# Two-layer transformer: four attention kinds, conditioned norms, gated feed-forward

A Trainium2 kernel in raw Bass, and a series of changes to it. Each change is traced through the code, then its result is given.

Each of two layers projects the tokens into `proj`, runs two attention groups ("A" and "B", then "C" and "D"), and applies a gated feed-forward in two halves. Weight slots pass through the two `raw` buffers; the scalar engine cuts a high part `whi`, the vector engine the remainder `wlo`, and the tensor engine forms each product with three matmuls in PSUM. For attention the pool scales head columns by `rs` or copies them into `jn`, the tensor engine transposes them, and the scalar engine moves the result out. The vector engine adds tables and takes row maxima, and the scalar engine takes exponentials. Counting semaphores order everything, and the `*_FREE` constants pre-load some of them so that the first uses of a buffer pass.

## The inputs

The reference program's inputs, by name, type and shape:

~~~text
x: float32 [1, 512, 1024]
c: float32 [1, 1024]
ada_w: float32 [2, 1024, 6144]
ada_b: float32 [2, 6144]
mix_norm_g: float32 [2, 1024]
ffn_norm_g: float32 [2, 1024]
ab_w_in: float32 [1, 1024, 2304]
ab_w_out: float32 [1, 1024, 1024]
a_q_norm: float32 [1, 64]
a_k_norm: float32 [1, 64]
a_sink: float32 [1, 8]
b_q_norm: float32 [1, 64]
b_k_norm: float32 [1, 64]
b_rel_bias: float32 [1, 8, 513]
cd_w_in: float32 [1, 1024, 2508]
cd_w_out: float32 [1, 1024, 1024]
c_q_norm: float32 [1, 64]
c_k_norm: float32 [1, 64]
c_forget_bias: float32 [1, 8]
d_q_norm: float32 [1, 64]
d_k_norm: float32 [1, 64]
ffn_w_gate_up: float32 [2, 1024, 5632]
ffn_w_down: float32 [2, 2816, 1024]
~~~

## The kernel

This version passes the check below. Parts that the changes do not touch are left out, as marked.

~~~python
from contextlib import ExitStack
import numpy as np
import concourse.bass as bass
from concourse import mybir
F32 = mybir.dt.float32
F32R = mybir.dt.float32r
BF16 = mybir.dt.bfloat16
I32 = mybir.dt.int32
ALU = mybir.AluOpType
ACT = mybir.ActivationFunctionType
AX = mybir.AxisListType
P = 128
D = 1024
S = 512
KC = D // P
TT = S // P
HD = 64
CHUNK = 64
FF = 2816
FT = FF // P
HALF = (12, 10)
AB_IN, CD_IN = 2304, 2508
IN_W = (AB_IN, CD_IN)
IN_SLOTS = (9, 10)
SLOT_BASE = (0, IN_SLOTS[0] + 4 + FT + 16)
REL = 256
RELW = 640
BIG = 1e30
OUT_OF_REACH = -1e38
TAKEN = -3.4e38
TOPK = 128
EPS = 1e-6
QA, KA, VA, QB, KB, VB = 0, 512, 640, 768, 1280, 1792
QC, KCOL, VC, FC, QD, KD, VD, QI, KI, WI = 0, 512, 1024, 1536, 1544, 2056, 2120, 2184, 2440, 2504
NORMED = (((QA, 10, 0), (QB, 16, 10)), ((QC, 16, 0), (QD, 9, 16)))
NSTAT = 26
class Group:
    def __init__(self, index, kind, qcol, qstat, kcol, kstat, vcol, qgain, kgain):
        self.index, self.kind = index, kind
        self.qcol, self.qstat, self.kcol, self.kstat = qcol, qstat, kcol, kstat
        self.vcol, self.qgain, self.kgain = vcol, qgain, kgain
        self.pair_keys = kind != "D"
GROUPS = (Group(0, "A", QA, 0, KA, 8, VA, 8, 9), Group(1, "B", QB, 10, KB, 18, VB, 10, 11),
          Group(2, "C", QC, 0, KCOL, 8, VC, 12, 13), Group(3, "D", QD, 16, KD, 24, VD, 14, 15))
JOB_BASE = (0, 8, 16, 24)
D_FIXED = 4
PAIRS = 4
UNITS_PER_PAIR = 2 * TT
W_FREE, RAW_FREE, ADA_FREE, ACC_FREE, PEV_FREE = 2, 2, 8, 2, 4
JOB_FREE, JEV_FREE, SC_FREE, SDV_FREE, PT_FREE, PTE_FREE, PV_FREE, O_FREE = 2, 2, 16, 2, 4, 2, 4, 2
GA_FREE, GHI_FREE, GLO_FREE = 2, 2, 2
def build_program(nc, x, c, ada_w, ada_b, mix_norm_g, ffn_norm_g, ab_w_in, ab_w_out, a_q_norm,
                  a_k_norm, a_sink, b_q_norm, b_k_norm, b_rel_bias, cd_w_in, cd_w_out,
                  c_q_norm, c_k_norm, c_forget_bias, d_q_norm, d_k_norm, ffn_w_gate_up,
                  ffn_w_down, out):
    ctx = ExitStack()
    with ctx:
        arena = nc.alloc_sbuf_tensor("arena", [P, 52000], F32)
        del arena
        base = [16640]
        def at(name, shape, dt=F32, offset=None):
            size = int(np.prod(shape[1:])) * (2 if dt == BF16 else 4)
            if offset is None:
                offset = base[0]
                base[0] += (size + 63) // 64 * 64
            t = nc.alloc_sbuf_tensor_at(name, shape, dt, offset=offset)
            return t, offset
        def sb(name, shape, dt=F32, offset=None):
            return at(name, shape, dt, offset)[0]
        xT = sb("xT", [P, KC, S])
        raw = [sb(f"raw{i}", [P, 2048]) for i in range(2)]
# ... lines 72 to 86 left out
        U = base[0]
# ... lines 88 to 91 left out
        TRI = sb("TRI", [P, 896], offset=U + TT * CD_IN * 4)
        SEL = sb("SEL", [8, 8, P], offset=U + TT * CD_IN * 4 + 3584)
# ... lines 94 to 97 left out
        DS_OFF = (0, 128, 384, 768)
        Ssb, Ssb_at = at("Ssb", [P, 4, 520])
        sq = [sb(f"sq{i}", [P, S]) for i in range(2)]
        tmp = [sb(f"tmp{i}", [P, S]) for i in range(2)]
        AD = sb("AD", [P, S])
        AW = sb("AW", [P, 256])
# ... lines 104 to 117 left out
        coef = sb("coef", [P, 4, 8])
        snk = sb("snk", [P, 8])
        fb = sb("fb", [P, 8])
        slopes = sb("slopes", [P, 8])
        ssq = sb("ssq", [P, TT, NSTAT])
        rt = sb("rt", [P, TT, NSTAT])
        rs = sb("rs", [P, TT, NSTAT])
        nt1 = sb("nt1", [P, TT, NSTAT])
        nms = sb("nms", [P, TT])
        nsr = sb("nsr", [P, TT])
        nrs = sb("nrs", [P, TT])
        nnt = sb("nnt", [P, TT])
        epsc = sb("epsc", [P, 1])
        zt = sb("zt", [P, TT, 8])
        za = sb("za", [P, TT, 8])
        ze = sb("ze", [P, TT, 8])
        wis = sb("wis", [P, TT, 4])
        nm = sb("nm", [P, 4])
        scr4 = sb("scr4", [P, 4])
        rsum = [sb(f"rsum{i}", [P, TT, 2]) for i in range(2)]
        rinv = [sb(f"rinv{i}", [P, TT, 2]) for i in range(2)]
        top8 = [sb(f"top8{i}", [P, 8]) for i in range(2)]
        assert base[0] <= 229000, base[0]
        psum = [ctx.enter_context(nc.psum_tensor(f"bank{i}", [P, 512], F32)) for i in range(8)]
        rel_scratch = nc.dram_tensor("rel_scratch", (8, RELW), F32, kind="Internal").ap()
        def sem(name):
            return ctx.enter_context(nc.semaphore(name))
        def sem(name):
            return ctx.enter_context(nc.semaphore(name))
        small_in = sem("small_in")
        x_in = sem("x_in")
        raw_in = [sem("raw_in0"), sem("raw_in1")]
        ada_in = [sem("ada_in0"), sem("ada_in1")]
        rel_in = sem("rel_in")
        rel_rev = sem("rel_rev")
        rel_out = sem("rel_out")
        bt_in = sem("bt_in")
        bt_ok = sem("bt_ok")
        y_out = sem("y_out")
        consts = sem("consts")
        tables = sem("tables")
        w_hi = sem("w_hi")
# ... lines 160 to 182 left out
        st_rt = sem("st_rt")
        st_ok = sem("st_ok")
        job_go = sem("job_go")
        job_in = sem("job_in")
        job_mm = sem("job_mm")
# ... lines 188 to 204 left out
        ix_ac = sem("ix_ac")
        tk = sem("tk")
        sel_done = sem("sel_done")
        ot_mm = sem("ot_mm")
        ot_hi = sem("ot_hi")
        ot_lo = sem("ot_lo")
        sink_in = sem("sink_in")
        o_rcp = sem("o_rcp")
        y_half = sem("y_half")
# ... lines 214 to 221 left out
        OUT_BASE = [SLOT_BASE[l] + IN_SLOTS[l] for l in range(2)]
        GU_BASE = [[OUT_BASE[l] + 4, OUT_BASE[l] + 4 + HALF[0] + 8] for l in range(2)]
        DN_BASE = [[GU_BASE[l][0] + HALF[0], GU_BASE[l][1] + HALF[1]] for l in range(2)]
        N_SMALL = 6 + 1 + 16 + 2
        IN_BASE = (0, IN_SLOTS[0])
        ALL_EV = [4 * (IN_BASE[l] + IN_SLOTS[l]) + PEV_FREE for l in range(2)]
        def in_width(l, j):
            return min(256, IN_W[l] - 256 * j)
        def slot_width(l, stage, half=0, j=0):
            if stage == "in":
                return KC * in_width(l, j)
            return HALF[half] * P if stage == "down" else 2048
        block = ctx.enter_context(nc.Block())
        @block.sync
        def _(sp):
# ... lines 237 to 241 left out
            for l in range(2):
# ... lines 243 to 246 left out
                sp.dma_start(rows1[112 + 8 * l:120 + 8 * l, :],
                             ffn_norm_g[l].rearrange("(r f) -> r f", f=P)).then_inc(small_in, 16)
            sp.dma_start(snk[:, :], a_sink.partition_broadcast(P)[:, 0, :]).then_inc(small_in, 16)
            sp.dma_start(fb[:, :], c_forget_bias.partition_broadcast(P)[:, 0, :])\
                .then_inc(small_in, 16)
# ... lines 252 to 254 left out
            def load(n, parity, dst_src):
                sp.wait_ge(w_lo, n + 1)
                for dst, src in dst_src:
                    sp.dma_start(dst, src).then_inc(raw_in[parity], 16)
            def in_slot(l, col, width, parity):
                dst = raw[parity][:, 0:KC * width].rearrange("p (k c) -> p k c", k=KC)
                src = w_in[l].rearrange("(k p) c -> p k c", p=P)
                return [(dst[:, 4 * a:4 * a + 4, :], src[:, 4 * a:4 * a + 4, bass.ds(col, width)])
                        for a in range(2)]
            def out_slot(l, i, parity):
                dst = raw[parity][:, :].rearrange("p (k c) -> p k c", k=KC)
                src = w_out[l].rearrange("(k p) c -> p k c", p=P)
                return [(dst[:, 4 * a:4 * a + 4, :],
                         src[:, 4 * a:4 * a + 4, 256 * i:256 * i + 256]) for a in range(2)]
            def gu_slot(l, col, parity):
                dst = raw[parity][:, :].rearrange("p (h k c) -> p h k c", h=2, k=KC)
                src = ffn_w_gate_up[l].rearrange("(k p) c -> p k c", p=P)
                return [(dst[:, h], src[:, :, bass.ds(col + FF * h, P)]) for h in range(2)]
            def down_slot(l, half, col, parity):
                n_k = HALF[half]
                row = P * HALF[0] * half
                dst = raw[parity][:, 0:n_k * P].rearrange("p (k c) -> p k c", k=n_k)
                src = ffn_w_down[l, row:row + P * n_k, :].rearrange("(k p) c -> p k c", p=P)
                m = n_k // 2
                return [(dst[:, a * m:a * m + m, :], src[:, a * m:a * m + m, bass.ds(col, P)])
                        for a in range(2)]
            for l in range(2):
# ... lines 282 to 290 left out
                if l == 0:
# ... lines 292 to 294 left out
                    sp.wait_ge(ac_step, 12 * 8 + ADA_FREE)
                    sp.dma_start(toep[:, :, :], bass.AP(tensor=rel_scratch.tensor, offset=0,
                                                        ap=[[1, P], [RELW, 8], [1, S]]))\
                        .then_inc(bt_in, 16)
# ... lines 299 to 320 left out
        def _(pool):
            n_const = [0]
            def step(ins):
                n_const[0] += 1
                ins.then_inc(consts, 1)
                pool.wait_ge(consts, n_const[0])
            def ada_load(l, a, col, half):
                pool.wait_ge(ac_step, a * 4 + 4)
                src = ada_w[l].rearrange("(k p) c -> p k c", p=P)
                pool.dma_start(ada[half][:, :, :],
                               src[:, 4 * half:4 * half + 4, bass.ds(col, 512)])\
                    .then_inc(ada_in[half], 16)
            for a in range(2):
# ... lines 334 to 339 left out
            step(nc.gpsimd.memset(epsc[:, :], EPS))
            step(nc.gpsimd.iota(adi[:, :], pattern=[[-1, S]], base=S - P, channel_multiplier=1))
            for a in range(2, 8):
                ada_load(0, a, 512 * (a // 2), a % 2)
            for h in range(8):
                step(nc.gpsimd.memset(slopes[:, h:h + 1], -2.0 ** (-(h + 1))))
            step(nc.gpsimd.memset(maskb[:, :], 0.0))
            step(nc.gpsimd.affine_select(out=maskb[:, :], in_=maskb[:, :], compare_op=ALU.is_ge,
                                         fill=-BIG, base=0, pattern=[[-1, P]],
                                         channel_multiplier=1))
            step(nc.gpsimd.tensor_copy(identb[:, :], ident[:, :]))
            with pool.Fori(0, 8) as i:
                for half in range(2):
                    ada_load(0, i * 2 + (8 + half), i * 512 + 2048, half)
            def scaled(n, parity, l, col, stat, doubled):
                pool.wait_ge(job_mm, n + 1)
                pool.sem_inc(job_go, 1)
                for h in range(2):
                    dh = 0 if doubled else h
                    ins = nc.gpsimd.tensor_tensor(
                        jn[parity][:, :, HD * h:HD * h + HD],
                        proj[l][:, :, bass.ds(col + HD * dh, HD)],
                        rs[:, :, bass.ds(stat + dh, 1)].to_broadcast([P, TT, HD]), ALU.mult)
                ins.then_inc(job_in, 1)
            def copied(n, parity, cols):
                pool.wait_ge(job_mm, n + 1)
                for h in range(2):
                    ins = nc.gpsimd.tensor_copy(jn[parity][:, :, HD * h:HD * h + HD],
                                                proj[1][:, :, cols[h]:cols[h] + HD])
                ins.then_inc(job_in, 1)
            for l in range(2):
                pool.wait_ge(p_ev, ALL_EV[l])
                pool.wait_ge(st_ok, l + 1)
                for g in GROUPS[2 * l:2 * l + 2]:
                    jb = JOB_BASE[g.index]
                    if g.kind == "D":
                        scaled(jb, 0, l, g.kcol, g.kstat, True)
                        copied(jb + 1, 1, (KI, KI))
                        for k in range(2):
                            copied(jb + 2 + k, k, (QI + P * k, QI + P * k + HD))
                        with pool.Fori(0, 2) as i:
                            for pp in range(2):
                                scaled(i * 2 + (jb + D_FIXED + pp), pp, l,
                                       i * 256 + (g.qcol + P * pp), i * 4 + (g.qstat + 2 * pp),
                                       False)
                        continue
                    with pool.Fori(0, 2) as i:
                        for pp in range(2):
                            scaled(i * 4 + (jb + 2 * pp), 0, l, i * 256 + (g.qcol + P * pp),
                                   i * 4 + (g.qstat + 2 * pp), False)
                            if g.kind == "A":
                                scaled(i * 4 + (jb + 2 * pp + 1), 1, l, i * HD + g.kcol,
                                       i + g.kstat, True)
                            else:
                                scaled(i * 4 + (jb + 2 * pp + 1), 1, l,
                                       i * 256 + (g.kcol + P * pp), i * 4 + (g.kstat + 2 * pp),
                                       False)
                if l == 0:
                    pool.wait_ge(bt_ok, 1)
                    with pool.Fori(0, 12) as i:
                        for half in range(2):
                            ada_load(1, i * 2 + (24 + half), i * 512, half)
                    pool.wait_ge(x_done, 8 + 24)
                    step(nc.gpsimd.memset(TRI[:, 0:384], 0.0))
                    step(nc.gpsimd.memset(TRI[:, 384:896], 1.0))
                    step(nc.gpsimd.affine_select(out=TRI[:, 384:512], in_=TRI[:, 384:512],
                                                 compare_op=ALU.is_ge, fill=0.0, base=0,
                                                 pattern=[[1, P]], channel_multiplier=-1))
                    step(nc.gpsimd.memset(SEL[:, :, :], 0.0))
                    step(nc.gpsimd.affine_select(out=SEL[:, :, :], in_=SEL[:, :, :],
                                                 compare_op=ALU.not_equal, fill=1.0, base=0,
                                                 pattern=[[-1, 8], [0, P]],
                                                 channel_multiplier=1))
        N_CONST0 = 5 + 8 + 3
        N_CONST1 = N_CONST0 + 5
        @block.scalar
        def _(act):
            act.sem_inc(p_ev, PEV_FREE)
            act.sem_inc(job_ev, JEV_FREE)
            act.sem_inc(pt_ev, PTE_FREE)
            act.sem_inc(g_hi, GHI_FREE)
            def cut_hi(n, b, landed, width):
                act.wait_ge(raw_in[b], landed)
                act.wait_ge(w_used, n + 1)
                nc.scalar.activation(whi[b][:, 0:width], raw[b][:, 0:width], ACT.Copy)\
                    .then_inc(w_hi, 1)
            def landed(n):
                return 32 * (n // 2 + 1)
            def square(q, b, x_ap, x_count):
                act.wait_ge(x_done, x_count)
                act.wait_ge(ss_mm, q)
                nc.scalar.activation(sq[b][:, :], x_ap, ACT.Square).then_inc(q_sq, 1)
            def norm_h(nn, shift, l):
                act.wait_ge(ss_mm, 8 * nn + 8 + 1)
                nc.scalar.activation(nsr[:, :], psum[6][:, 0:TT], ACT.Sqrt, bias=epsc[:, 0:1],
                                     scale=1.0 / D).then_inc(n_rt, 1)
                for k in range(KC):
                    act.wait_ge(h_t, 8 * nn + k + 1)
                    nc.scalar.activation(hhi[:, k, :], tmp[k % 2][:, :], ACT.Identity,
                                         bias=mods[:, l, shift + k:shift + k + 1])\
                        .then_inc(h_hi, 1)
            def in_out(l, s, j, t, width, col):
                if t < 3:
                    act.wait_ge(p_mm, s * 3 + (t + 1))
                else:
                    act.wait_ge(w_used, s + (SLOT_BASE[l] - IN_BASE[l] + 1 + W_FREE))
                nc.scalar.activation(proj[l][:, t, bass.ds(col, width)],
                                     psum[t][:, 0:width], ACT.Copy).then_inc(p_ev, 1)
            act.wait_ge(consts, 4)
            act.wait_ge(cols_d, 2)
            nc.scalar.activation(cond[:, :], cols2[:, 0:8], ACT.Silu).then_inc(cond_ok, 1)
# ... lines 451 to 453 left out
            for l in range(2):
# ... lines 455 to 494 left out
                def turned(n, parity, dst, gain):
                    act.wait_ge(job_mm, n + (1 + JOB_FREE))
                    nc.scalar.activation(dst, psum[5 + parity][:, :], ACT.Copy,
                                         scale=gain).then_inc(job_ev, 1)
                for g in GROUPS[2 * l:2 * l + 2]:
# ... lines 500 to 514 left out
                    def jobs(i, pp):
                        act.wait_ge(sc_mm, i * 16 + 8 * (4 * g.index + pp + 1))
                        q_gain = qg8[:, g.qgain:g.qgain + 1]
                        if g.kind == "D":
                            turned(i * 2 + (jb + D_FIXED + pp), pp, qT[pp][:, :], q_gain)
                        else:
                            turned(i * 4 + (jb + 2 * pp), 0, qT[pp][:, :], q_gain)
                            turned(i * 4 + (jb + 2 * pp + 1), 1, kT[pp][:, :],
                                   cols2[:, g.kgain:g.kgain + 1])
                    def width(t):
                        if g.kind == "A":
                            return P * min(t + 1, 2)
                        return P * (t + 1)
                    def exps(i, u):
                        t, h, pp = u % 8 // 2, u % 2, u // 8
                        w = width(t) + (g.kind == "A")
                        if u % 8 == 0:
                            act.wait_ge(o_done, i * 2 + (4 * g.index + pp + 1))
                        act.wait_ge(sc_mx, i * 16 + (ub + u + 1))
                        nc.scalar.activation(Ssb[:, u % 4, 0:w], Ssb[:, u % 4, 0:w], ACT.Exp,
                                             bias=nm[:, u % 4:u % 4 + 1],
                                             accum_out=rsum[pp][:, t, h:h + 1]).then_inc(sc_ex, 1)
                    def probs_out(i, u):
                        w = width(u % 8 // 2)
                        act.wait_ge(pt_mm, i * 16 + (ub + u + 1 + PT_FREE))
                        act.wait_ge(pv_mm, i * 16 + (ub + u + 1))
                        nc.scalar.activation(PTs[:, u % 4, 0:w], psum[2 + u % 2][:, 0:w],
                                             ACT.Copy).then_inc(pt_ev, 1)
# ... lines 543 to 562 left out
                for half in range(2):
                    nh, n0, f0 = HALF[half], GU_BASE[l][half], FT * l + HALF[0] * half
                    def hidden(n, f, b, out_ap):
                        act.wait_ge(w_used, n + (1 + W_FREE))
                        act.wait_ge(g_a, f + 1)
                        nc.scalar.activation(sq[b][:, :], psum[2 * b][:, :], ACT.Silu)\
                            .then_inc(g_si, 1)
                        act.wait_ge(g_a, f + (1 + GA_FREE))
                        nc.scalar.activation(out_ap, tmp[b][:, :], ACT.Copy).then_inc(g_hi, 1)
                    with act.Fori(0, nh // 2 - 1) as pair_of_slots:
                        i = pair_of_slots * 2
                        for j in range(2):
                            b = (n0 + j + 1) % 2
                            cut_hi(i + (n0 + j + 1), b, i * 16 + landed(n0 + j + 1), 2048)
                            hidden(i + (n0 + j), i + (f0 + j), j,
                                   acthi[:, bass.ds(i + j, 1), :])
                    for j in (nh - 2, nh - 1):
                        nxt = 2048 if j < nh - 1 else nh * P
# ... lines 581 to 583 left out
                    with act.Fori(0, 3) as pair_of_slots:
                        i = pair_of_slots * 2
                        for j in range(2):
                            b = (n0 + j + 1) % 2
                            cut_hi(i + (n0 + j + 1), b, i * 16 + landed(n0 + j + 1), nh * P)
                            if half == 1 and l == 0:
                                square(i + (16 * l + 16 + j), j, xT[:, bass.ds(i + j, 1), :],
                                       i + (24 * l + 24 + j + 1))
                    for j in (6, 7):
# ... lines 593 to 604 left out
        def _(dve):
            dve.sem_inc(w_lo, RAW_FREE)
            dve.sem_inc(ac_step, ADA_FREE)
            dve.sem_inc(sc_dv, SDV_FREE)
            dve.sem_inc(o_done, O_FREE)
            dve.sem_inc(g_a, GA_FREE)
            dve.sem_inc(g_lo, GLO_FREE)
            links = [0]
            def link(ins):
                links[0] += 1
                ins.then_inc(dchain, 1)
                dve.wait_ge(dchain, links[0])
            def cut_lo(n, b, width):
                dve.wait_ge(w_hi, n + 1)
                nc.vector.tensor_tensor(wlo[b][:, 0:width], raw[b][:, 0:width],
                                        whi[b][:, 0:width], ALU.subtract).then_inc(w_lo, 1)
# ... lines 621 to 635 left out
            def take_mods(l, lo, hi, panels):
                dve.wait_ge(acc_used, panels + ACC_FREE)
                link(nc.vector.tensor_tensor(mods[:, l, lo:hi], psum[7][:, lo:hi],
                                             cols1[:, 48 * l + lo:48 * l + hi], ALU.add))
            def take_coef(nn, l, scale, gain):
                link(nc.vector.scalar_tensor_tensor(
                    out=coef[:, nn, :], in0=mods[:, l, scale:scale + 8], scalar=1.0,
                    in1=cols1[:, gain:gain + 8], op0=ALU.add, op1=ALU.mult))
            def inverse(out_ap, root, mean, t1):
                link(nc.vector.reciprocal(out_ap, root))
                link(nc.vector.tensor_tensor(t1, out_ap, out_ap, ALU.mult))
                link(nc.vector.tensor_tensor(t1, t1, mean, ALU.mult))
                link(nc.vector.tensor_scalar(t1, t1, -0.5, 1.5, ALU.mult, ALU.add))
                return nc.vector.tensor_tensor(out_ap, out_ap, t1, ALU.mult)
            def norm_h(nn, l, shift):
                dve.wait_ge(n_rt, nn + 1)
# ... lines 652 to 659 left out
                def lo(k):
                    dve.wait_ge(h_hi, 8 * nn + k + 1)
                    nc.vector.scalar_tensor_tensor(
                        out=hlo[:, k, :], in0=tmp[k % 2][:, :],
                        scalar=mods[:, l, shift + k:shift + k + 1], in1=hhi[:, k, :],
                        op0=ALU.add, op1=ALU.subtract).then_inc(h_lo, 1)
                for k in range(KC):
                    if k >= 2:
                        dve.wait_ge(h_lo, 8 * nn + k - 1)
                    nc.vector.scalar_tensor_tensor(
                        out=tmp[k % 2][:, :], in0=xT[:, k, :], scalar=coef[:, nn, k:k + 1],
                        in1=psum[5][:, :], op0=ALU.mult, op1=ALU.mult).then_inc(h_t, 1)
                    if k:
                        lo(k - 1)
                lo(KC - 1)
            for r, (dst, n) in enumerate(((cols1, P), (cols2, 16))):
                dve.wait_ge(rows_t, 2)
                nc.vector.tensor_copy(dst[:, :], psum[5][:, P * r:P * r + n]).then_inc(cols_d, 1)
            dve.wait_ge(cols_d, 2)
            link(nc.vector.tensor_scalar(qg8[:, :], cols2[:, :], HD ** -0.5, None, ALU.mult))
            for k in range(KC):
                dve.wait_ge(xt_mm, k + 1)
                nc.vector.tensor_copy(xT[:, k, :], psum[k % 2][:, :]).then_inc(x_done, 1)
            dve.wait_ge(consts, 5)
            nc.vector.scalar_tensor_tensor(out=AD[:, :], in0=adi[:, :], scalar=-1.0,
                                           in1=adi[:, :], op0=ALU.mult, op1=ALU.max)\
                .then_inc(tables, 1)
            dve.wait_ge(tables, 1)
            link(nc.vector.memset(AD[0:CHUNK, 448:512], BIG))
            link(nc.vector.tensor_copy(AW[:, :], AD[:, 256:512]))
            link(nc.vector.memset(AW[0:CHUNK, 0:64], BIG))
            link(nc.vector.memset(AW[CHUNK:P, 0:128], BIG))
            dve.wait_ge(rel_in, 16)
            nc.vector.tensor_copy(relv[:, 384:RELW], relv[:, 383:384].to_broadcast([8, 256]))\
                .then_inc(rel_rev, 1)
            dve.wait_ge(cond_ok, 1)
            for panel in range(4):
                ada_panel(panel, 16 * (panel + 1), panel % 2)
            take_mods(0, 0, 16, 4)
            take_coef(0, 0, 8, 96)
            cut_lo(0, 0, 2048)
            for l in range(2):
# ... lines 702 to 726 left out
                inverse(rs[:, :, 0:nst], rt[:, :, 0:nst], ssq[:, :, 0:nst],
                        nt1[:, :, 0:nst]).then_inc(st_ok, 1)
                if l == 0:
                    dve.wait_ge(bt_in, 16)
                    link(nc.vector.tensor_copy(BT[:, :, :], toep[:, :, ::-1]))
                    nc.vector.memset(BT[0:CHUNK, :, S - CHUNK:S], -BIG).then_inc(bt_ok, 1)
                    dve.wait_ge(bt_ok, 1)
                else:
                    link(nc.vector.tensor_tensor(
                        zt[:, :, :], proj[1][:, :, FC:FC + 8],
                        fb[:, :].unsqueeze(1).to_broadcast([P, TT, 8]), ALU.add))
                    nc.vector.scalar_tensor_tensor(out=za[:, :, :], in0=zt[:, :, :], scalar=-1.0,
                                                   in1=zt[:, :, :], op0=ALU.mult, op1=ALU.max)\
                        .then_inc(fg_z, 1)
                    link(nc.vector.tensor_scalar(zt[:, :, :], zt[:, :, :], 0.0, None, ALU.min))
# ... lines 742 to 747 left out
                for g in GROUPS[2 * l:2 * l + 2]:
                    ub = 32 * g.index
                    if g.kind == "D":
                        for t in range(1, TT):
                            w = P * (t + 1)
                            row = dsel[:, DS_OFF[t]:DS_OFF[t] + w]
                            for h in range(4):
                                v = 4 * (t - 1) + h
                                dve.wait_ge(ix_rl, v + 1)
                                by = wis[:, t, h:h + 1]
                                if h == 0:
                                    ins = nc.vector.tensor_scalar(row, sq[h % 2][:, 0:w], by, 0.0,
                                                                  ALU.mult, ALU.add)
                                else:
                                    dve.wait_ge(ix_ac, v)
                                    ins = nc.vector.scalar_tensor_tensor(
                                        out=row, in0=sq[h % 2][:, 0:w], scalar=by, in1=row,
                                        op0=ALU.mult, op1=ALU.add)
                                ins.then_inc(ix_ac, 1)
                        dve.wait_ge(ix_ac, 12)
                        for t in range(1, TT):
                            w = P * (t + 1)
                            row = dsel[:, DS_OFF[t]:DS_OFF[t] + w]
                            link(nc.vector.memset(
                                dsel[0:CHUNK, DS_OFF[t] + w - 64:DS_OFF[t] + w], OUT_OF_REACH))
                            for q in range(TOPK // 8):
                                s = TOPK // 8 * 2 * (t - 1) + 2 * q
                                nc.vector.max(top8[0][:, :], row).then_inc(tk, 1)
                                dve.wait_ge(tk, s + 1)
                                nc.vector.match_replace(row, top8[0][:, :], row, TAKEN)\
                                    .then_inc(tk, 1)
                                dve.wait_ge(tk, s + 2)
                            link(nc.vector.tensor_scalar(row, row, 2 * OUT_OF_REACH, BIG,
                                                         ALU.is_gt, ALU.mult))
                            link(nc.vector.tensor_tensor(row, row, AD[:, S - w:S], ALU.add))
                        link(nc.vector.tensor_copy(dsel[:, 0:P], AD[:, S - P:S]))
                    def unit(i, u):
                        t, h, pp = u % 8 // 2, u % 2, u // 8
                        w = P * (min(t + 1, 2) if g.kind == "A" else t + 1)
                        dve.wait_ge(sc_mm, i * 16 + (ub + u + 1 + SC_FREE))
                        dve.wait_ge(pt_mm, i * 16 + (ub + u + 1))
                        head = i * 4 + (2 * pp + h)
                        if g.kind == "A":
                            table, by = AW[:, 256 - w:256], slopes[:, bass.ds(head, 1)]
                        elif g.kind == "B":
                            table, by = BT[:, bass.ds(head, 1), S - w:S], 1.0
                        elif g.kind == "C":
                            table, by = nck[:, bass.ds(head, 1), 0:w], 1.0
                        else:
                            table = dsel[:, DS_OFF[t]:DS_OFF[t] + w]
                            by = slopes[:, bass.ds(head, 1)]
                        s_out = Ssb[:, u % 4, 0:w]
                        if g.kind in "AD":
                            nc.vector.scalar_tensor_tensor(
                                out=s_out, in0=table, scalar=by, in1=psum[u % 2][:, 0:w],
                                op0=ALU.mult, op1=ALU.add).then_inc(sc_dv, 1)
                        else:
                            nc.vector.tensor_tensor(s_out, psum[u % 2][:, 0:w],
                                                    table if g.kind == "A" else
                                                    table.rearrange("p a w -> p (a w)"),
                                                    ALU.add).then_inc(sc_dv, 1)
                        if g.kind == "A":
                            link_sink = nc.vector.tensor_copy(Ssb[:, u % 4, w:w + 1],
                                                              snk[:, bass.ds(head, 1)])
                            link_sink.then_inc(sink_in, 1)
                            dve.wait_ge(sink_in, i * 16 + (ub + u + 1))
                            w += 1
                        dve.wait_ge(sc_dv, i * 16 + (ub + u + 1 + SDV_FREE))
                        nc.vector.tensor_reduce(nm[:, u % 4:u % 4 + 1], Ssb[:, u % 4, 0:w],
                                                AX.X, ALU.max, negate=True).then_inc(sc_mx, 1)
                    def normalise(i, pp):
                        pair = i * 2 + (4 * g.index + pp)
                        dve.wait_ge(pv_mm, i * 16 + (ub + 8 * pp + 8 + PV_FREE))
                        nc.vector.reciprocal(rinv[pp][:, :, :], rsum[pp][:, :, :])\
                            .then_inc(o_rcp, 1)
                        dve.wait_ge(o_rcp, pair + 1)
                        bank = psum[4 if pp == 0 else 7]
                        src = bank[:, :].rearrange("p (t c) -> p t c", t=TT)
                        for h in range(2):
                            ins = nc.vector.tensor_tensor(
                                proj[l][:, :, bass.ds(i * 256 + (g.qcol + P * pp + HD * h), HD)],
                                src[:, :, HD * h:HD * h + HD],
                                rinv[pp][:, :, h:h + 1].to_broadcast([P, TT, HD]), ALU.mult)
# ... lines 831 to 841 left out
                def add_chunk(bank, gate, m, x_ap):
                    nc.vector.scalar_tensor_tensor(
                        out=x_ap, in0=psum[bank][:, :], scalar=mods[:, l, bass.ds(gate + m, 1)]
                        if not isinstance(m, int) else mods[:, l, gate + m:gate + m + 1],
                        in1=x_ap, op0=ALU.mult, op1=ALU.add).then_inc(x_done, 1)
# ... lines 847 to 854 left out
                for half in range(2):
                    nh, n0, f0 = HALF[half], GU_BASE[l][half], FT * l + HALF[0] * half
                    def hidden(n, f, b, hi_ap, lo_ap):
                        dve.wait_ge(g_si, f + 1)
                        dve.wait_ge(g_hi, f + 1)
                        dve.wait_ge(g_lo, f + 1)
                        nc.vector.tensor_tensor(tmp[b][:, :], sq[b][:, :], psum[2 * b + 1][:, :],
                                                ALU.mult).then_inc(g_a, 1)
                        dve.wait_ge(g_hi, f + (1 + GHI_FREE))
                        nc.vector.tensor_tensor(lo_ap, tmp[b][:, :], hi_ap, ALU.subtract)\
                            .then_inc(g_lo, 1)
                    with dve.Fori(0, nh // 2 - 1) as pair_of_slots:
                        i = pair_of_slots * 2
                        for j in range(2):
# ... lines 869 to 871 left out
                            hidden(i + (n0 + j), i + (f0 + j), j,
                                   acthi[:, bass.ds(i + j, 1), :], actlo[:, bass.ds(i + j, 1), :])
                    for j in (nh - 2, nh - 1):
                        cut_lo(n0 + j + 1, (n0 + j + 1) % 2, 2048 if j < nh - 1 else nh * P)
# ... lines 876 to 883 left out
                    with dve.Fori(0, 3) as pair_of_slots:
                        i = pair_of_slots * 2
                        for j in range(2):
                            cut_lo(i + (n0 + j + 1), (n0 + j + 1) % 2, nh * P)
                            dve.wait_ge(w_used, i + (n0 + j + 1 + W_FREE))
                            add_chunk(4 + j, 40, i + j, xT[:, bass.ds(i + j, 1), :])
                    for j in (6, 7):
                        if not (l == 1 and half == 1 and j == 7):
# ... lines 892 to 895 left out
        def _(pe):
            pe.sem_inc(w_used, W_FREE)
            pe.sem_inc(acc_used, ACC_FREE)
            pe.sem_inc(job_mm, JOB_FREE)
            pe.sem_inc(sc_mm, SC_FREE)
            pe.sem_inc(pt_mm, PT_FREE)
            pe.sem_inc(pv_mm, PV_FREE)
            pe.sem_inc(ss_mm, 1)
            def three(dst, a_hi, a_lo, b_hi, b_lo, first, last):
                nc.tensor.matmul(dst, a_hi, b_hi, start=first, stop=False)
                nc.tensor.matmul(dst, a_hi, b_lo, start=False, stop=False)
                return nc.tensor.matmul(dst, a_lo, b_hi, start=False, stop=last)
            def sum_squares(q, b, first, last):
                pe.wait_ge(q_sq, q + 1)
                for t in range(TT):
                    ins = nc.tensor.matmul(psum[6][:, t:t + 1], sq[b][:, P * t:P * t + P],
                                           ones[:, 0:1], start=first and t == 0, stop=last,
                                           skip_group_check=True)
                ins.then_inc(ss_mm, 1)
            def spread(nn):
                pe.wait_ge(n_dg, nn + 1)
                for t in range(TT):
                    ins = nc.tensor.matmul(psum[5][:, P * t:P * t + P], ones[:, :], diag[:, t, :],
                                           start=True, stop=True)
                ins.then_inc(n_bc, 1)
            def mods_mm(panel, b, col):
                pe.wait_ge(ac_step, panel * 8 + (8 + ADA_FREE))
                for j in range(4):
                    ins = nc.tensor.matmul(psum[7][:, bass.ds(col + j, 1)],
                                           acc[b][:, P * j:P * j + P], ones[:, 0:1],
                                           start=True, stop=True)
                ins.then_inc(acc_used, 1)
            pe.wait_ge(consts, 3)
            pe.wait_ge(small_in, 16 * N_SMALL)
            nc.tensor.transpose(psum[5][:, 0:P], rows1[:, :], ident[:, :]).then_inc(rows_t, 1)
# ... lines 931 to 944 left out
            for l in range(2):
# ... lines 946 to 949 left out
                def project(n, s, j, width):
                    b = (n0 + j) % 2
                    pe.wait_ge(w_lo, n + (1 + RAW_FREE))
                    for t in range(TT):
                        pe.wait_ge(p_ev, s * 4 + (t + 1))
                        for k in range(KC):
                            tok = slice(P * t, P * t + P)
                            cols = slice(k * width, k * width + width)
                            ins = three(psum[t][:, 0:width], hhi[:, k, tok],
                                        hlo[:, k, tok], whi[b][:, cols], wlo[b][:, cols],
                                        k == 0, k == KC - 1)
                        ins.then_inc(p_mm if t < 3 else w_used, 1)
# ... lines 962 to 969 left out
                if l == 1:
                    pe.wait_ge(consts, N_CONST1)
                    pe.wait_ge(fg_n, 1)
                    pe.wait_ge(p_ev, ALL_EV[1])
# ... lines 974 to 985 left out
                if l == 0:
                    pe.wait_ge(mods_done, 1)
                pe.wait_ge(consts, N_CONST0)
                for g in GROUPS[2 * l:2 * l + 2]:
                    jb, ub = JOB_BASE[g.index], 32 * g.index
                    def turn(n, parity):
                        pe.wait_ge(job_in, n + 1)
                        pe.wait_ge(job_ev, n + 1)
                        for t in range(TT):
                            ins = nc.tensor.transpose(psum[5 + parity][:, P * t:P * t + P],
                                                      jn[parity][:, t, :], ident[:, :])
                        ins.then_inc(job_mm, 1)
# ... lines 998 to 1013 left out
                    def jobs(i, pp):
                        if g.kind == "D":
                            turn(i * 2 + (jb + D_FIXED + pp), pp)
                        else:
                            for q in range(2):
                                turn(i * 4 + (jb + 2 * pp + q), q)
                    def scores(i, u):
# ... lines 1021 to 1027 left out
                        rows = slice(HD * h, HD * h + HD)
                        first = max(t - 1, 0) if g.kind == "A" else 0
                        w = P * (t + 1 - first)
                        keys = kfix[rows, 0, :] if g.kind == "D" else kT[pp][rows, :]
# ... lines 1032 to 1045 left out
                    def turn_probs(i, u):
                        t = u % 8 // 2
                        pe.wait_ge(sc_ex, i * 16 + (ub + u + 1))
                        pe.wait_ge(pt_ev, i * 16 + (ub + u + 1))
                        for k in range(min(t + 1, 2) if g.kind == "A" else t + 1):
                            ins = nc.tensor.transpose(psum[2 + u % 2][:, P * k:P * k + P],
                                                      Ssb[:, u % 4, P * k:P * k + P], ident[:, :])
                        ins.then_inc(pt_mm, 1)
                    def values(i, u):
# ... lines 1055 to 1097 left out
                def chunk(bank, b, nk, cols, hi, lo):
                    for k in range(nk):
                        a = cols(k)
                        ins = three(psum[bank][:, :], whi[b][:, a:a + P], wlo[b][:, a:a + P],
                                    hi[:, k, :], lo[:, k, :], k == 0, k == nk - 1)
                    return ins
# ... lines 1104 to 1119 left out
                    def gate_up(n, f, b, j):
                        pe.wait_ge(w_lo, n + (1 + RAW_FREE))
                        pe.wait_ge(g_a, f + 1)
                        for q in range(2):
                            ins = chunk(2 * j + q, b, KC, lambda k: 1024 * q + P * k, hhi, hlo)
                        ins.then_inc(w_used, 1)
# ... lines 1126 to 1134 left out
                    def down(n, y, b, j):
                        pe.wait_ge(w_lo, n + (1 + RAW_FREE))
                        pe.wait_ge(x_done, y + 7)
                        chunk(4 + j, b, nh, lambda k: P * k, acthi, actlo).then_inc(w_used, 1)
# ... lines 1139 to 1159 left out
_INS = ['x', 'c', 'ada_w', 'ada_b', 'mix_norm_g', 'ffn_norm_g', 'ab_w_in', 'ab_w_out', 'a_q_norm',
# ... lines 1161 to 1163 left out
_OUTS = [((1, 512, 1024), 'float32')]
def kernel(**inputs):
# ... lines 1166 to 1171 left out
    for name in _INS:
        a = _np.ascontiguousarray(inputs[name])
        arrays[f"in_{name}_dram"] = a
        args.append(nc.dram_tensor(f"in_{name}_dram", a.shape, _mybir.dt.from_np(a.dtype),
                                   kind="ExternalInput").ap())
    for i, (shape, dtype) in enumerate(_OUTS):
        dt = _mybir.dt.from_np(_np.dtype(dtype))
        args.append(nc.dram_tensor(f"out_{i}_dram", shape, dt, kind="ExternalOutput").ap())
# ... lines 1180 to 1183 left out
~~~

## The check

Each version is built for the chip and then run in the instruction-level simulator with its race detector on. The run must end, and the outputs must be finite and agree with the reference within bounds. A version can fail by a data race (a PSUM bank conflict among them), a semaphore race, a deadlock, NaN or inf, wrong values, a read of memory that it has not written, or a refusal by the build. The simulator fills memory that was never written with NaN and refuses most reads of bytes that still belong to an earlier tile.

## Change 1, to the kernel above

This one passes the check and is taken as given; later changes start from it.

~~~diff
--- before.py
+++ after.py
@@ -136,12 +136,10 @@
         scr4 = sb("scr4", [P, 4])
         rsum = [sb(f"rsum{i}", [P, TT, 2]) for i in range(2)]
         rinv = [sb(f"rinv{i}", [P, TT, 2]) for i in range(2)]
-        top8 = [sb(f"top8{i}", [P, 8]) for i in range(2)]
+        top8 = sb("top8", [P, 8])
         assert base[0] <= 229000, base[0]
         psum = [ctx.enter_context(nc.psum_tensor(f"bank{i}", [P, 512], F32)) for i in range(8)]
         rel_scratch = nc.dram_tensor("rel_scratch", (8, RELW), F32, kind="Internal").ap()
-        def sem(name):
-            return ctx.enter_context(nc.semaphore(name))
         def sem(name):
             return ctx.enter_context(nc.semaphore(name))
         small_in = sem("small_in")
@@ -772,9 +770,9 @@
                                 dsel[0:CHUNK, DS_OFF[t] + w - 64:DS_OFF[t] + w], OUT_OF_REACH))
                             for q in range(TOPK // 8):
                                 s = TOPK // 8 * 2 * (t - 1) + 2 * q
-                                nc.vector.max(top8[0][:, :], row).then_inc(tk, 1)
+                                nc.vector.max(top8[:, :], row).then_inc(tk, 1)
                                 dve.wait_ge(tk, s + 1)
-                                nc.vector.match_replace(row, top8[0][:, :], row, TAKEN)\
+                                nc.vector.match_replace(row, top8[:, :], row, TAKEN)\
                                     .then_inc(tk, 1)
                                 dve.wait_ge(tk, s + 2)
                             link(nc.vector.tensor_scalar(row, row, 2 * OUT_OF_REACH, BIG,
@@ -807,9 +805,8 @@
                                                     table.rearrange("p a w -> p (a w)"),
                                                     ALU.add).then_inc(sc_dv, 1)
                         if g.kind == "A":
-                            link_sink = nc.vector.tensor_copy(Ssb[:, u % 4, w:w + 1],
-                                                              snk[:, bass.ds(head, 1)])
-                            link_sink.then_inc(sink_in, 1)
+                            nc.vector.tensor_copy(Ssb[:, u % 4, w:w + 1],
+                                                  snk[:, bass.ds(head, 1)]).then_inc(sink_in, 1)
                             dve.wait_ge(sink_in, i * 16 + (ub + u + 1))
                             w += 1
                         dve.wait_ge(sc_dv, i * 16 + (ub + u + 1 + SDV_FREE))
~~~

## Change 2, on top of change 1

~~~diff
--- before.py
+++ after.py
@@ -350,8 +350,8 @@
                 for half in range(2):
                     ada_load(0, i * 2 + (8 + half), i * 512 + 2048, half)
             def scaled(n, parity, l, col, stat, doubled):
+                pool.wait_ge(st_ok, l + 1)
                 pool.wait_ge(job_mm, n + 1)
-                pool.sem_inc(job_go, 1)
                 for h in range(2):
                     dh = 0 if doubled else h
                     ins = nc.gpsimd.tensor_tensor(
@@ -367,7 +367,6 @@
                 ins.then_inc(job_in, 1)
             for l in range(2):
                 pool.wait_ge(p_ev, ALL_EV[l])
-                pool.wait_ge(st_ok, l + 1)
                 for g in GROUPS[2 * l:2 * l + 2]:
                     jb = JOB_BASE[g.index]
                     if g.kind == "D":
~~~

The change moves the pool's wait on `st_ok` from the head of the layer loop into `scaled` and deletes the increment of `job_go` there. Two things are to be checked: whether every pool read of `rs` follows `st_ok` reaching `l + 1`, with `copied` needing no such wait, and whether no engine waits on a value of `job_go`.

`scaled` multiplies `proj[l]` by `rs` after `pool.wait_ge(st_ok, l + 1)`, now the first line of its body. The vector engine raises `st_ok` on the last of the five instructions of `inverse`; `link` awaits each of the four before it. A count of `l + 1` therefore means that layer's `rs` is complete. The first job of each layer is a `scaled` call, job 0 for "A" and job 16 for "C", so the wait keeps its position ahead of all the layer's jobs; later calls find the count already reached. `copied` reads `proj[1]` alone, and `pool.wait_ge(p_ev, ALL_EV[l])`, 80 for layer 1, still covers that.

A job's handshake uses three semaphores. `turn` waits on `job_in` and `job_ev`, `turned` waits on `job_mm`, and both pool helpers wait on `job_mm` at `n + 1`. `job_go` enters none of these waits, and no printed line waits on it. It rose 29 times, in `scaled` only, against 32 jobs, so it could not number them. Its removal takes away no order.

Verdict: it passes the check.

Result: the version passed the check.

## Change 3, on top of change 1

~~~diff
--- before.py
+++ after.py
@@ -408,7 +408,7 @@
                                                  compare_op=ALU.not_equal, fill=1.0, base=0,
                                                  pattern=[[-1, 8], [0, P]],
                                                  channel_multiplier=1))
-        N_CONST0 = 5 + 8 + 3
+        N_CONST0 = 5 + 1 + 8 + 3
         N_CONST1 = N_CONST0 + 5
         @block.scalar
         def _(act):
@@ -678,7 +678,7 @@
             for k in range(KC):
                 dve.wait_ge(xt_mm, k + 1)
                 nc.vector.tensor_copy(xT[:, k, :], psum[k % 2][:, :]).then_inc(x_done, 1)
-            dve.wait_ge(consts, 5)
+            dve.wait_ge(consts, N_CONST0 - 12)
             nc.vector.scalar_tensor_tensor(out=AD[:, :], in0=adi[:, :], scalar=-1.0,
                                            in1=adi[:, :], op0=ALU.mult, op1=ALU.max)\
                 .then_inc(tables, 1)
~~~

The change raises `N_CONST0`, and with it `N_CONST1`, by one, and writes the vector engine's wait on `consts` as `N_CONST0 - 12`. Two things are to be checked: whether the pool can bring `consts` to `N_CONST0` and `N_CONST1` before the tensor engine must pass those waits, and whether the vector engine's wait covers the `iota` that fills `adi`.

The pool raises `consts` once per `step`. By the sum in the version it starts from, 5 steps run through the `iota`, 8 fill `slopes`, and 3 make `maskb` and `identb`: 16 before the layer loop. Five more, on `TRI` and `SEL`, stand under `if l == 0:` behind groups "A" and "B", so the total is 21. `N_CONST0` is now 17 and `N_CONST1` is 22.

In layer 0 the tensor engine meets `pe.wait_ge(consts, N_CONST0)` before any `turn`. Count 17 is the first `TRI` memset, which the pool reaches only after 16 jobs. `job_mm` starts at 2 from `JOB_FREE`, so jobs 0 and 1 pass at 1 and 2. Job 2 needs 3, which only a `turn` supplies, and every `turn` is behind the wait for 17. Pool and tensor engine wait for each other. The 22 against 21 in layer 1 is a second fault, never reached.

The vector engine's wait is 17 - 12 = 5, the count of the `iota`, so `adi` stays covered.

Verdict: it deadlocks.

Result: the version deadlocked.

~~~text
DeadlockException: Deadlock detected!
simulate(): machine quiescent with 6 timeline(s) still parked — deadlock:
  Core 0: PE waits for PL, PL waits for PE.
  The program has branches, so an instruction said to be still to come may never run.
  Core 0: PE is stuck at I-5762 (RegisterMove, just after kernel.py:904): consts (Sem112) is 16 and must be >= 17. PL I-903 (Memset, kernel.py:401) would add 1, but comes 47 instructions after I-710, where PL is stuck; 4 more instructions would add to it.
  Core 0: PL is stuck at I-710 (EventSemaphore, just before kernel.py:357): job_mm (Sem142) is 2 and must be >= 3. PE I-5775 (Matmult, kernel.py:992) would add 1, but comes 7 instructions after I-5762, where PE is stuck; 17 more instructions would add to it.
[cut]
~~~

## Change 4, on top of change 1

~~~diff
--- before.py
+++ after.py
@@ -367,7 +367,6 @@
                 ins.then_inc(job_in, 1)
             for l in range(2):
                 pool.wait_ge(p_ev, ALL_EV[l])
-                pool.wait_ge(st_ok, l + 1)
                 for g in GROUPS[2 * l:2 * l + 2]:
                     jb = JOB_BASE[g.index]
                     if g.kind == "D":
@@ -393,7 +392,6 @@
                                        i * 256 + (g.kcol + P * pp), i * 4 + (g.kstat + 2 * pp),
                                        False)
                 if l == 0:
-                    pool.wait_ge(bt_ok, 1)
                     with pool.Fori(0, 12) as i:
                         for half in range(2):
                             ada_load(1, i * 2 + (24 + half), i * 512, half)
~~~

The change removes two waits from the pool's layer loop, the one on `st_ok` before the groups and the one on `bt_ok` before the `ada_load` calls for layer 1. Two things are to be checked: whether `scaled` reads `rs` only after the vector engine has finished it, and whether those loads write `ada` only after every earlier use of its bytes has ended.

In layer 0 the pool now passes `pool.wait_ge(p_ev, ALL_EV[l])`, which is 4 * 9 + 4 = 40: 36 evictions by the scalar engine plus `PEV_FREE`. It goes straight to job 0 of group "A". There `scaled` waits for `job_mm` at 1, and `pe.sem_inc(job_mm, JOB_FREE)` has already made it 2. After `pool.sem_inc(job_go, 1)`, which waits for nothing, it multiplies by `rs[:, :, bass.ds(stat + dh, 1)]`. `rs` is filled by the vector engine's `inverse`, five instructions from `reciprocal(out_ap, root)` to the one that raises `st_ok`. Neither `p_ev` nor `job_mm` counts any of the five, so nothing holds the read until they finish. In layer 0 no earlier layer has filled `rs`, and the pool reads bytes never written; a chip could scale the heads by leftover bytes.

The `ada_load` calls for layer 1 keep their wait on `ac_step`, 100 for `a` = 24 and 104 for 25. They stand behind the 16 jobs of "A" and "B", so the pool meets the unguarded read of `rs` first.

Verdict: it reads memory that it has not written, or goes out of bounds.

Result: the version read memory that it had not written, or went out of bounds.

~~~text
RuntimeError: Attempt to read data for sbuf tensor rs_112 (id: 70) accessed memory that's uninitialized
~~~
